# A change to a kernel

A Trainium2 kernel in raw Bass. Each change is traced through the code before it is run; then its result is given, and at the end why.

## The inputs

From the reference program:

~~~python
D_MODEL = 1024
BATCH = 1
SEQ = 256
DEPTH = 2
N_META = 16
D_MIX = D_MODEL
ATTN_WIDTH = D_MIX // 2
CONV_CH = D_MIX - ATTN_WIDTH
N_ATTN_HEADS = 4
V_HEAD_DIM = ATTN_WIDTH // N_ATTN_HEADS
HEAD_DIM = V_HEAD_DIM // 2
QK_WIDTH = N_ATTN_HEADS * 2 * HEAD_DIM
IN_WIDTH = 2 * QK_WIDTH + ATTN_WIDTH + 2 * CONV_CH
CONV_WIDTH = 31
D_FF = -(-8 * D_MODEL // (3 * 256)) * 256
ROPE_THETA = 10000.0
Q_BLOCK = 128
NORM_EPS = 1e-5
DEPTH_2 = 1
GDN_HEADS = 8
GDN_DK = 128
GDN_DV = 128
GDN_CONV = 4
GDN_CHUNK = 64
DIL_PATTERN = ((128, 1), (512, 4), (2048, 16))
DIL_HEADS_PER_GROUP = 4
DIL_HD = 128
DIL_BLOCK = 128
N_EXPERTS = 64
TOP_K = 8
N_GROUPS = 8
TOPK_GROUPS = 4
D_EXPERT = 256
D_SHARED = 256
ROUTE_SCALE = 2.5
MOE_TOKEN_BLOCK = 512
EPS = 1e-6
GDN_QK_W = GDN_HEADS * GDN_DK
GDN_V_W = GDN_HEADS * GDN_DV
N_DIL_GROUPS = len(DIL_PATTERN)
DIL_HEADS = N_DIL_GROUPS * DIL_HEADS_PER_GROUP
DIL_W = DIL_HEADS * DIL_HD
DIL_OUT_W = DIL_HEADS_PER_GROUP * DIL_HD
def setup_inputs(seed=0):
    out = dict(first_inputs(seed))
    for name, value in second_inputs(seed + 1).items():
        if name != "x":
            out[name + "_2"] = value
    return out
def setup_inputs(seed=0):
    import zlib
    import numpy as np
    out = dict(_drawn_inputs(seed))
    spreads = {}
    factors = {'gdn_norm_g_2': 3.454, 'dil_q_norm_g_2': 6.506, 'dil_k_norm_g_2': 4.086}
    for name, (base, spread) in spreads.items():
        noise = np.random.default_rng([zlib.crc32(name.encode()), seed]).standard_normal(out[name].shape)
        drawn = base * np.exp(spread * noise) if base else spread * noise
        out[name] = __import__('jax').numpy.asarray(drawn.astype(out[name].dtype))
    for name, factor in factors.items():
        out[name] = (out[name] * factor).astype(out[name].dtype)
    return out
~~~

## The kernel

This version passes the check below. Parts that the changes do not touch are left out, as marked.

~~~python
from contextlib import ExitStack
import math
import numpy as np
import concourse.bass as bass
from concourse import mybir
ALU = mybir.AluOpType
ACT = mybir.ActivationFunctionType
F32 = mybir.dt.float32
F32R = mybir.dt.float32r
I32 = mybir.dt.int32
BF16 = mybir.dt.bfloat16
AX_X = mybir.AxisListType.X
ds = bass.ds
P = 128
D = 1024
DC = D // P
# ... lines 17 to 30 left out
RING = 6
SLOT = 2048
IN_SLOTS, ADA_SLOTS, OUT_SLOTS, GU_SLOTS, DN_SLOTS = 10, 12, 4, FC, 12
OUT0 = IN_SLOTS + ADA_SLOTS
LAYER_SLOTS = OUT0 + OUT_SLOTS + GU_SLOTS + DN_SLOTS
assert LAYER_SLOTS % RING == 0
T = SEQ
# ... lines 38 to 41 left out
EXPERTS = 64
# ... lines 43 to 56 left out
RB0 = EX0 + 3
BS = 64
MAX_BLOCKS = (TOP * T + (BS - 1) * EXPERTS) // BS
NBLK = (MAX_BLOCKS + 1) // 2 * 2 + 2
FAR = 16384
QMIX, QFFN, QADA, QC, QCW, QGN, QDQ, QDK, QAL, QDT, QRB = np.cumsum([0, 8, 8, 48, 8, 96, 1, 1, 1, 1, 1]).tolist()
NPAR2 = QRB + EXPERTS
KD0, KD1, KLEV, KLOW, KUP = np.cumsum([0, 3 * 128, 3 * 256, 6 * 128, 128]).tolist()
NCST2 = KUP + 128
# ... lines 66 to 72 stand in the diff
    stream, xT, par1, consts, final_g, out = (args[k] for k in ("stream", "xT", "par1", "consts", "final_g", "out"))
    par2_d, consts2, w_ba_d, w_router_d = (args[k] for k in ("par2", "consts2", "w_ba", "w_router"))
    consts3_d = args["consts3"]
    NSLOT = stream.shape[0]
    TURNS = -(-NSLOT // RING)
    with ExitStack() as ctx:
        def sb(name, shape, dt=F32):
            return ctx.enter_context(nc.sbuf_tensor(name, shape, dt))
        rounded = {}
        with ExitStack() as over:
            upto = 0
            for name, o, *shape in OVERLAYS:
                if o > upto:
                    over.enter_context(nc.sbuf_tensor(f"before_{name}", [P, o - upto], F32))
                rounded[name] = over.enter_context(nc.sbuf_tensor(name, [P] + shape, F32R))
                upto = o + int(np.prod(shape))
        ring = sb("ring", [P, RING, SLOT])
# ... lines 90 to 93 left out
        ones, ident, rot = cst[:, 0:128], cst[:, 128:256], cst[:, 256:384]
# ... lines 95 to 142 left out
        ps = ctx.enter_context(nc.psum_tensor("ps", [P, 8, 512], F32))
# ... lines 144 to 148 left out
        lint = sb("lint", [1, NBLK + 1], I32)
        def region(o, *shape):
            n = int(np.prod(shape))
            v = big[:, o:o + n]
            names = "abcd"[:len(shape)]
            if len(shape) > 1:
                v = v.rearrange(f"p ({' '.join(names)}) -> p {' '.join(names)}", **dict(zip(names[:-1], shape[:-1])))
            return v
# ... lines 157 to 192 left out
        w_r = region(19584, DC, EXPERTS)
        cst3 = region(20096, NCST3)
        h2p = [region(1024 * i, D).bitcast(BF16).rearrange("p (t d) -> p t d", t=2) for i in range(3)]
        h2r = region(17664, 4, 512)
        yhi, ylo, STr = (rounded[n] for n in ("yhi", "ylo", "STr"))
# ... lines 198 to 206 stand in the diff
        E = region(8100, NBLK)
        posT = region(8200, T)
        pair_n = region(8456, 1)
        Pb = region(8500, 2, NBLK)
        Wb = region(8700, 2, NBLK)
        sel_T = region(8900, T)
        esil = region(9344, 512)
        hid = region(11392, 2, T)
# ... lines 215 to 220 left out
        def sem(name, per_layer=0):
            SEM[name] = ctx.enter_context(nc.semaphore(name))
            COUNT[name] = per_layer
            return SEM[name]
        loaded = sem("loaded")
        stepped = sem("stepped")
        out_done = sem("out_done")
        ring_full = [sem(f"ring_full{j}") for j in range(RING)]
        slot_done = sem("slot_done", LAYER_SLOTS)
# ... lines 230 to 271 left out
        gate_act = sem("gate_act", FC)
        hff_ready = sem("hff_ready", FC)
        at_part = sem("at_part", 4)
        chain_v = sem("chain_v")
# ... lines 276 to 282 stand in the diff
        padded = sem("padded")
        gemm_out = sem("gemm_out")
        msum = sem("msum")
        mroot = sem("mroot")
# ... lines 287 to 334 left out
        s_ready = sem("s_ready")
        ysq = sem("ysq")
        ysum = sem("ysum")
        yroot = sem("yroot")
# ... lines 339 to 361 stand in the diff
        hg_ready = sem("hg_ready")
        blk_silu = sem("blk_silu")
        blk_hid = sem("blk_hid")
        t_full = sem("t_full")
        t_out = sem("t_out")
        d_half = sem("d_half")
        yhi_ready = sem("yhi_ready")
        ylo_ready = sem("ylo_ready")
# ... lines 370 to 377 left out
        def W_alone(eng, name, value, l=0):
            W(eng, name, value, l)
            eng.sem_inc(stepped, 1)
# ... lines 381 to 383 left out
        def _(sp):
            sp.dma_start(h[:, :, :], xT).then_inc(loaded, 16)
            sp.dma_start(cst[:, :], consts).then_inc(loaded, 16)
            sp.dma_start(par_all[:, :, :], par1).then_inc(loaded, 16)
            sp.dma_start(fin_g[:, :], final_g).then_inc(loaded, 16)
            sp.dma_start(par2[:, :], par2_d).then_inc(loaded, 16)
            sp.dma_start(w_ba[:, :, :], w_ba_d).then_inc(loaded, 16)
            sp.dma_start(cs[:, :], par2_d[:, QC:QC + DC]).then_inc(loaded, 16)
            sp.dma_start(small[:, 40:48], par2_d[:, QC:QC + DC]).then_inc(loaded, 16)
            for j in range(RING):
                sp.dma_start(ring[:, j, :], stream[j, :, :]).then_inc(ring_full[j], 16)
            def refill(i, j):
                sp.wait_ge(slot_done, i - RING + 1)
                src = stream[i, :, :] if isinstance(i, int) else stream[ds(i, 1), :, :].rearrange("a p n -> (a p) n")
                sp.dma_start(ring[:, j, :], src).then_inc(ring_full[j], 16)
            with sp.Fori(1, RB0 // RING) as t:
                for j in range(RING):
                    refill(t * RING + j, j)
            for i in range(RB0 // RING * RING, RB0):
# ... lines 403 to 416 stand in the diff
        @block.tensor
        def _(pe):
            mm = nc.tensor.matmul
            def slot(s, turn0):
                pe.wait_ge(ring_full[s % RING], (turn0 + s // RING + 1) * 16)
                return ring[:, s % RING, :]
# ... lines 423 to 428 left out
            def pair(w, rhs, banks, order=range(DC), cols=L, wait=None, even=True):
# ... lines 430 to 437 left out
                m.then_inc(slot_done, 1)
            pe.wait_ge(loaded, LOADS)
            pe.wait_ge(cs_ready, 1)
            with pe.Fori(0, DEPTH) as l:
# ... lines 442 to 446 left out
                mm(ps[:, 6, 0:2], ones[0:HD, :], small[0:HD, 0:2], start=True, stop=True).then_inc(lam_sum, 1)
# ... lines 448 to 504 left out
                def modulate(u):
# ... lines 506 to 511 left out
                    m.then_inc(slot_done, 1)
# ... lines 513 to 788 left out
            for b in range(4):
                pe.wait_ge(ysq, b + 1)
                mm(ps[:, 4 + b, :], ones, MA_sq[:, b, :], start=True, stop=True).then_inc(ysum, 1)
            pe.wait_ge(gemm_out, UP0)
            for m_ in range(2):
# ... lines 794 to 798 left out
                m.then_inc(slot_done, 1)
            for j in range(4):
# ... lines 801 to 808 left out
                m.then_inc(slot_done, 1)
            for j in range(4):
                w = slot(B2 + OUT2 + j, 0).rearrange("p (k n c) -> p k n c", k=8, n=2)
                for n in range(2):
                    for k in range(DC):
                        if j == 0 and n == 0 and k % 2 == 0:
                            pe.wait_ge(merged, k // 2 + 1)
                        m = mm(ps[:, j, n * T:(n + 1) * T], w[:, k, n, :], sga[:, k, :], start=k == 0, stop=k == DC - 1)
                m.then_inc(slot_done, 1)
            token_sums(2)
            pe.wait_ge(loaded2, 32)
            for t in range(2):
                for k in range(DC):
                    pe.wait_ge(hm_ready, DC + k + 1)
                    m = mm(ps[:, 6, t * EXPERTS:(t + 1) * EXPERTS], hm[:, k, t * P:(t + 1) * P], w_r[:, k, :],
                           start=k == 0, stop=k == DC - 1)
            m.then_inc(sc_full, 1)
            for g in range(4):
                for i in range(4):
                    k = 4 * (g % 2) + i
                    m = nc.tensor.transpose(ps[:, (4, 7, 2, 3)[g], i * P:(i + 1) * P],
                                            hm[:, k, (g // 2) * P:(g // 2 + 1) * P], ident)
                m.then_inc(tm_full, 1)
            ET, EJ = divmod(EX0, RING)
            for b in range(2):
                w = slot(EJ + b, ET).rearrange("p (k n c) -> p k n c", k=8, n=2)
                for n in range(2):
# ... lines 836 to 842 stand in the diff
                nc.tensor.transpose(ps[0:EXPERTS, 6, t * P:(t + 1) * P], rt[:, 8 + t, 0:EXPERTS], ident)
            for t in range(2):
                m = nc.tensor.transpose(ps[0:EXPERTS, 6, T + t * P:T + (t + 1) * P],
                                        rt[:, 10, t * EXPERTS:(t + 1) * EXPERTS], ident)
            m.then_inc(ct_full, 1)
# ... lines 848 to 854 stand in the diff
                    for f_ in range(2):
                        m = mm(ps[:, 4 + 2 * t + half, :], hid[:, f_, t * P:(t + 1) * P], w_sh[:, f_, half * 512:(half + 1) * 512],
# ... lines 857 to 878 stand in the diff
                            m = mm(ps[:, 1, k * BS:(k + 1) * BS], part[:, t, k * P:(k + 1) * P], Sr[:, t, :],
                                   start=t + i == 0, stop=t + i == 3)
                m.then_inc(g_full, 1)
            def turn_places(b):
                for t in range(2):
                    mm(ps[0:BS, 0, t * P:(t + 1) * P], Sr[:, t, :], ident_r, start=True, stop=True)
                for t in range(2):
                    m = mm(ps[0:BS, 0, T:T + 1], SW[:, t, :], ones[:, 0:1], start=t == 0, stop=t == 1)
                m.then_inc(t_full, 1)
            def scatter(q, last=False):
                for t in range(2):
                    for half in range(2):
                        for i, part in enumerate((yhi, ylo)):
                            m = mm(ps[:, 4 + 2 * t + half, :], STr[0:BS, 1 - q, t * P:(t + 1) * P],
                                   part[0:BS, half * 512:(half + 1) * 512], start=False, stop=last and i == 1,
                                   skip_group_check=True)
                        if last:
                            m.then_inc(acc_full, 1)
            pe.wait_ge(tm_lo, 8)
            gather(0)
            pe.wait_ge(zero_ready, 1)
# ... lines 900 to 929 stand in the diff
            pe.wait_ge(acc_out, 4)
            for k in range(DC):
                for t in range(2):
                    m = nc.tensor.transpose(ps[:, k // 2, (k % 2) * T + t * P:(k % 2) * T + (t + 1) * P],
                                            acc_sb[:, t, k * P:(k + 1) * P], ident)
# ... lines 935 to 937 left out
        def _(act):
# ... lines 939 to 943 left out
            def root_of_mean(l, which, eps):
                W(act, "norm_sum", which + 1, l)
                f(root[:, 0, :], ps[:, 7, 0:L], ACT.Sqrt, bias=eps, scale=1.0 / D).then_inc(norm_root, 1)
            act.wait_ge(loaded, LOADS)
            act.wait_ge(zeroed, 4)
            f(cs[:, :], small[:, 40:48], ACT.Silu).then_inc(cs_ready, 1)
            with act.Fori(0, DEPTH) as l:
                def slot_out(s):
                    act.wait_ge(slot_done, l * LAYER_SLOTS + s + 1)
# ... lines 953 to 963 left out
                for j in range(8):
                    chunk_out(8 + j)
                    f(raw[:, j, :], ps[:, j % 4, 0:L], ACT.Copy).then_inc(raw_ready, 1)
                for j in range(HEADS + 2):
                    if j < HEADS:
                        chunk_out(16 + j)
                        f(vT[:, j, :], ps[:, j % 4, 0:L], ACT.Copy).then_inc(vT_ready, 1)
                    if j >= 2:
# ... lines 972 to 974 left out
                        f(V[:, 0:2, i, :], bank[:, 0:2, :], ACT.Copy).then_inc(v_ready, 1)
                        f(V[0:META, 2, i, :], bank[0:META, 2, :], ACT.Copy).then_inc(v_ready, 1)
# ... lines 977 to 979 left out
                f(root[:, 1, :], ps[:, 1, 0:L], ACT.Sqrt, bias=small[:, 60:61], scale=1.0 / (CC * P)).then_inc(var_root, 1)
                W(act, "xn_ready", 1, l)
                for c in range(CC):
                    g, b = par[:, PLG + c:PLG + c + 1], par[:, PLB + c:PLB + c + 1]
                    f(lnv[:, c, :], xc[:, c, :], ACT.Identity, bias=b, scale=g).then_inc(ln_act, 1)
                    f(lns[:, c, :], xc[:, c, :], ACT.Sigmoid, bias=b, scale=g).then_inc(ln_act, 1)
# ... lines 986 to 1007 left out
                def copy_out(head):
                    W(act, "o_full", head + 1, l)
                    f(oraw[:, head, :], ps[:, 2 + head % 2, 0:L], ACT.Copy).then_inc(o_copied, 1)
                    f(mod[:, ds(l * 24 + 6 * head, 6)], ps[:, 2 + head % 2, L:L + 6], ACT.Copy).then_inc(o_copied, 1)
# ... lines 1012 to 1021 left out
                f(root[:, :, :], ps[:, 4:8, 0:L], ACT.Sqrt, bias=small[:, 60:61], scale=1.0 / P).then_inc(sub_root, 1)
                squares(l, 1, lambda g: 1 + 4 * g + 4)
                root_of_mean(l, 1, small[:, 60:61])
                def silu_gate(i, q, need):
                    act.wait_ge(slot_done, l * LAYER_SLOTS + OUT0 + OUT_SLOTS + 1 + i)
                    if need is not None:
                        W(act, "hff_ready", need, l)
                    f(sgu[:, q, :], ps[:, 2 * q, 0:L], ACT.Silu).then_inc(gate_act, 1)
# ... lines 1030 to 1037 left out
            def token_squares(which, need):
# ... lines 1039 to 1042 left out
                f(root[:, 0, 0:T], ps[:, 7, 0:T], ACT.Sqrt, bias=e2, scale=1.0 / D).then_inc(norm_root, 1)
# ... lines 1044 to 1048 left out
            act.dma_start(c2, consts2).then_inc(loaded2, 16)
            shift(0, 0)
            def landed(i):
                act.wait_ge(slot_done, B2 + i + 1)
            def head_root(j, scale):
# ... lines 1054 to 1056 left out
                f(root2[:, j % 2, :], ps[:, 2, :], ACT.Sqrt, bias=e2, scale=scale).then_inc(mroot, 1)
            def turned_out(full, value, bank, dest, a0, done):
                act.wait_ge(full, value)
                src = ps[:, bank, :].rearrange("p (a t e) -> p a t e", a=2, t=2)
                f(dest[:, :, a0:a0 + 2, :].rearrange("p t a e -> p a t e"), src, ACT.Copy).then_inc(done, 1)
            for i in range(DIL_SLOTS):
                landed(i)
                if i < 12:
                    f(dqk[:, 2 * i:2 * i + 2, :].rearrange("p a b -> p (a b)"), ps[:, i % 2, :], ACT.Copy).then_inc(chain_a, 1)
                    f(sqd[:, i % 2, :], ps[:, i % 2, :], ACT.Square).then_inc(gemm_out, 1)
                else:
                    f(vst[:, i % 2].rearrange("p a b -> p (a b)"), ps[:, i % 2, :], ACT.Copy).then_inc(gemm_out, 1)
# ... lines 1069 to 1085 left out
            def dil_exps(d):
# ... lines 1087 to 1092 left out
                f(tiny[:, o + 8:o + 11], tiny[:, o:o + 3], ACT.Exp, scale=-1.0, bias=tiny[:, o + 3:o + 4]).then_inc(dexp, 1)
            def dil_probs_out(d):
# ... lines 1095 to 1098 left out
                f(dst[:, :, 0:t + 1, :], src[:, :, 0:t + 1, :], ACT.Copy).then_inc(dpt_ready, 1)
            def dil_y_out(d):
                hs, t = divmod(d, 2)
                act.wait_ge(do_full, d + 1)
                f(yb[:, hs, t * P:(t + 1) * P], ps[:, 6, 0:P], ACT.Copy).then_inc(yb_ready, 1)
            act.wait_ge(padded, 1)
            for n in range(14):
                if n < 12:
# ... lines 1107 to 1109 left out
                    f(gpad[:, n % 2, :, 3:], ps[:, n % 2, :].rearrange("p (a b) -> p a b", a=2), ACT.Copy).then_inc(gemm_out, 1)
# ... lines 1111 to 1118 left out
                if n < 12:
                    act.wait_ge(gconv, n + 1)
                    dst = gq[:, 2 * n:2 * n + 2, :] if n < 4 else gk[:, 2 * n - 8:2 * n - 6, :] if n < 8 else vst[:, n % 2]
                    f(dst, gacc[:, n % 2], ACT.Silu).then_inc(gsilu, 1)
# ... lines 1123 to 1135 left out
            f(GB[:, :, :].rearrange("p a b -> p (a b)"), flat[:, 4 * 512:8 * 512], ACT.Copy).then_inc(gb_out, 1)
            f(tiny[:, 32:64], ps[:, 3, 0:32], ACT.Copy).then_inc(gb_out, 1)
# ... lines 1138 to 1145 left out
            for m_ in range(24):
# ... lines 1147 to 1149 left out
                f(Wts[:, m_ % 2].rearrange("p a b -> p (a b)"), ps[:, 2 + 3 * (m_ % 2), :], ACT.Copy).then_inc(wt_copied, 1)
# ... lines 1151 to 1159 left out
                f(dst.rearrange("p a b -> p (a b)"), ps[:, (GATE0 + j) % 2, :], ACT.Sigmoid).then_inc(gemm_out, 1)
            for c in range(4):
                gate_out(2 * c)
                act.wait_ge(oc_full, c + 1)
                f(yo[:, :, c * CHUNK:(c + 1) * CHUNK], ps[:, 4 + c % 2, :].rearrange("p (a b) -> p a b", a=GH), ACT.Copy)\
# ... lines 1165 to 1171 stand in the diff
                f(MA_sq[:, b, :], yo[:, 2 * b:2 * b + 2, :].rearrange("p a b -> p (a b)"), ACT.Square).then_inc(ysq, 1)
            for b in range(4):
                act.wait_ge(ysum, b + 1)
                f(MB_rt[:, b, :], ps[:, 4 + b, :], ACT.Sqrt, bias=e2, scale=1.0 / P).then_inc(yroot, 1)
# ... lines 1176 to 1179 left out
            for g in range(4):
                act.wait_ge(tm_full, g + 1)
                f(h2p[0][:, g // 2, (g % 2) * 512:(g % 2 + 1) * 512], ps[:, (4, 7, 2, 3)[g], :], ACT.Copy).then_inc(tm_hi, 1)
            for g in range(4):
                act.wait_ge(tm_lo, g + 1)
                f(h2p[1][:, g // 2, (g % 2) * 512:(g % 2 + 1) * 512], h2r[:, g, :], ACT.Copy).then_inc(tm_hi, 1)
            act.wait_ge(slot_done, EX0 + 1)
            f(esil, ps[:, 0, :], ACT.Silu).then_inc(sh_silu, 1)
            act.wait_ge(ct_full, 1)
# ... lines 1189 to 1218 stand in the diff
        @block.vector
        def _(dve):
            v = nc.vector
            class Chain:
# ... lines 1223 to 1242 left out
            with dve.Fori(0, DEPTH) as l:
                Chain.base, Chain.n = l * CHAIN, 0
                dve.wait_ge(h_added, l * COUNT["h_added"] + 1)
                v.tensor_copy(par[:, :], par_all[:, ds(l, 1), :].rearrange("p a n -> p (a n)")).then_inc(par_ready, 1)
# ... lines 1247 to 1262 left out
                for c in range(CC):
                    W(dve, "glu_sig", c + 1, l)
                    v.scalar_tensor_tensor(zpad[:, c, PAD:], ps[:, 2 * (c % 2), 0:L], par[:, PBG + c:PBG + c + 1],
                                           sgl[:, c, :], ALU.add, ALU.mult).then_inc(glu_done, 1)
                    W(dve, "glu_done", c + 1, l)
                    convolve(20)
                for j in range(8):
# ... lines 1270 to 1274 left out
                    v.tensor_tensor(qk[:, j, :], rt1[:, j % 2, :], rt2[:, j % 2, :], ALU.add).then_inc(qk_ready, 1)
# ... lines 1276 to 1301 left out
                def difference(u):
# ... lines 1303 to 1313 left out
                    v.scalar_tensor_tensor(A[0:rows, u % 2, 0:keys], Pr[0:rows, u % 2, 0, 0:keys], small[0:rows, o:o + 1],
                                           Pt[0:rows, u % 2, 0:keys], ALU.mult, ALU.add).then_inc(a_ready, 1)
# ... lines 1316 to 1330 left out
                for n in range(DC):
                    if n % 2 == 0:
                        W(dve, "even_full", IN_SLOTS + n // 2 + 1, l)
                    else:
                        dve.wait_ge(slot_done, l * LAYER_SLOTS + OUT0 + n // 2 + 1)
                    v.tensor_tensor(h[:, n, :], h[:, n, :], ps[:, n % 4, 0:L], ALU.add).then_inc(h_added, 1)
# ... lines 1337 to 1343 left out
                for half in range(2):
                    dve.wait_ge(slot_done, l * LAYER_SLOTS + OUT0 + OUT_SLOTS + GU_SLOTS + 6 * half + 6)
# ... lines 1346 to 1378 left out
            dve.wait_ge(loaded2, 16)
# ... lines 1380 to 1439 left out
            v.tensor_scalar(R(1), g8[0:GH, 3, :], 1.0, None, ALU.add).then_inc(gate_v1, 1)
# ... lines 1441 to 1464 left out
            for p in range(2):
                v.tensor_tensor(MA[:, p], MA[:, p], col(32, p), ALU.add).then_inc(d_built, 1)
            for p in range(2):
                link(v.tensor_tensor(MB[:, p], up, GB[:, :, p * P:(p + 1) * P], ALU.add))
            for p in range(2):
                v.tensor_tensor(MB[:, p], MB[:, p], col(32, p), ALU.subtract).then_inc(d_built, 1)
# ... lines 1471 to 1514 left out
            for c in range(4):
                p, r = c // 2, slice(CHUNK * (c % 2), CHUNK * (c % 2) + CHUNK)
                dve.wait_ge(vn_full, c + 1)
                v.tensor_tensor(vn[r, :, :].rearrange("p a b -> p (a b)"), MA[r, p, :, :].rearrange("p a b -> p (a b)"),
                                flat[r, 1024:2048], ALU.subtract).then_inc(vn_ready, 1)
# ... lines 1520 to 1532 left out
            for m_ in range(2):
                dve.wait_ge(slot_done, B2 + UP0 + m_ + 1)
# ... lines 1535 to 1537 left out
            for j in range(4):
                dve.wait_ge(slot_done, B2 + UP0 + 2 + j + 1)
                d = sga[:, 2 * j:2 * j + 2, :].rearrange("p a b -> p (a b)")
                link(v.tensor_tensor(d, d, ps[:, 4 + j, :], ALU.mult))
                v.tensor_tensor(d, d, sgb[:, 2 * j:2 * j + 2, :].rearrange("p a b -> p (a b)"), ALU.add).then_inc(merged, 1)
            for j in range(4):
                dve.wait_ge(slot_done, B2 + OUT2 + j + 1)
                for n in range(2):
                    c = 2 * j + n
                    v.scalar_tensor_tensor(x[:, c, :], ps[:, j, n * T:(n + 1) * T], mod[:, 16 + c:17 + c], x[:, c, :],
                                           ALU.mult, ALU.add).then_inc(x_ready, 1)
# ... lines 1549 to 1556 left out
            v.tensor_copy(ident_r, ident).then_inc(zero_ready, 1)
# ... lines 1558 to 1593 left out
            for g in range(4):
                dve.wait_ge(tm_hi, g + 1)
                o = slice((g % 2) * 512, (g % 2 + 1) * 512)
                v.tensor_tensor(h2r[:, g, :], ps[:, (4, 7, 2, 3)[g], :], h2p[0][:, g // 2, o], ALU.subtract).then_inc(tm_lo, 1)
            for g in range(4):
                dve.wait_ge(tm_hi, 4 + g + 1)
                o = slice((g % 2) * 512, (g % 2 + 1) * 512)
# ... lines 1601 to 1621 stand in the diff
            far = cst3[:, KFAR:KFAR + NBLK].rearrange("p (a b) -> p a b", a=1).to_broadcast([P, 2, NBLK])
            v.tensor_tensor(Pb[:, :, :], ps[:, 3, 0:2 * NBLK].rearrange("p (a b) -> p a b", a=2), far, ALU.subtract)
            link(v.tensor_copy(Wb[:, :, :], ps[:, 3, 2 * NBLK:4 * NBLK].rearrange("p (a b) -> p a b", a=2)))
            def places(b):
                c = slice(b, b + 1) if isinstance(b, int) else ds(b, 1)
                for t in range(2):
                    v.tensor_scalar(Sr[:, t, :], cst3[:, KSLOT:KSLOT + BS], Pb[:, t, c], None, ALU.is_equal)
                for t in range(2):
# ... lines 1630 to 1636 stand in the diff
            dve.wait_ge(count_ready, 2)
            pairs = dve.value_load(lint[0:1, NBLK:NBLK + 1], min_val=1, max_val=NBLK // 2 - 1)
            with dve.Fori(0, pairs) as t:
# ... lines 1640 to 1654 stand in the diff
            for c in range(DC):
                if c % 2 == 0:
                    dve.wait_ge(y_full, c // 2 + 1)
                v.scalar_tensor_tensor(x[:, c, :], flat[:, c * T:(c + 1) * T], mod[:, 40 + c:41 + c], x[:, c, :],
                                       ALU.mult, ALU.add).then_inc(x_ready, 1)
        @block.gpsimd
        def _(pool):
# ... lines 1662 to 1666 left out
            tt = nc.gpsimd.tensor_tensor
# ... lines 1668 to 1687 left out
            pool.wait_ge(loaded2, 16)
            for m_ in range(24):
# ... lines 1690 to 1692 left out
                if m_ >= 2:
                    pool.wait_ge(wt_full, m_ - 1)
                tt(Ms[:, m_ % 2], MA[:, b // 2, 4 * (b % 2):4 * (b % 2) + 4, :], lev[s_], ALU.mult).then_inc(m_ready, 1)
                if m_ % 4 == 3 and m_ // 4 < 4:
# ... lines 1697 to 1702 stand in the diff
def first_block_stream(x):
    parts = []
    for l in range(DEPTH):
        w = x["w_in"][l]
        pairs = [(12 + c, 16 + c) for c in range(4)] + [(2 * i, 2 * i + 1) for i in range(6)]
        parts += chunk_pairs(w, pairs)
# ... lines 1709 to 1712 left out
        for half in range(2):
# ... lines 1714 to 1761 left out
    before = (i < np.arange(P)[None, :]) * 1.0
# ... lines 1763 to 1766 left out
def second_block_stream(x):
# ... lines 1768 to 1771 left out
    pairs = lambda n: [(2 * i, 2 * i + 1) for i in range(n)]
# ... lines 1773 to 1809 left out
def kernel(**inputs):
# ... lines 1811 to 1814 left out
    args = {n[3:]: nc.dram_tensor(n, a.shape, F32, kind="ExternalInput").ap() for n, a in arrays.items()}
    args["out"] = nc.dram_tensor("out_xT", (P, DC, T), F32, kind="ExternalOutput").ap()
# ... lines 1817 to 1819 left out
~~~

## The check

Each version is built for the chip and then run in the instruction-level simulator with its race detector on. The run must end, and the outputs must be finite and agree with the reference within bounds. A version can fail by a data race, a semaphore race, a deadlock, NaN or inf, wrong values, a read of memory that it has not written, or a refusal by the build. The simulator fills memory that was never written with NaN and refuses most reads of bytes that still belong to an earlier tile. The race detector takes semaphore waits and drains, with what follows from them, as order. Queue order serves between TensorE's matmuls and transposes, except in the row-tile case below; on another engine it does not order a compute instruction's write after an earlier compute instruction's read, whatever the distance. It also counts as data races, when nothing orders them, two engines on one PSUM bank and 32-partition quadrant, reads included; two matmuls from different row tiles of one tiling mode into one bank and quadrant; and two Pool instructions in which different Q7 cores both read or both write the same 16 partitions, the cores being counted from each operand's start partition. A wait on an engine's compute instruction covers its earlier compute instructions. Most reads of SBUF or PSUM bytes last written under another tensor's name are refused, padding included.

## Change 1, to the kernel above

~~~diff
--- before.py
+++ after.py
@@ -66,7 +66,11 @@
 KR0, KR1, KB, KFAR, KSLOT, KTHR, KE3 = np.cumsum([0, T, T, NBLK, NBLK, BS, T // BS]).tolist()
 NCST3 = KE3 + 1
 BIG0 = RING * SLOT + 2 * DC * L
-OVERLAYS = [("yhi", BIG0 + 4096, D), ("ylo", BIG0 + 5120, D), ("STr", BIG0 + 6272, 2, T)]
+OVERLAYS = [(f"wlo{j}", j * SLOT, SLOT) for j in range(RING)] + [
+    ("yhi", BIG0 + 4096, D), ("ylo", BIG0 + 5120, D), ("STr", BIG0 + 6272, 2, T),
+    ("whi0", BIG0 + 21104, SLOT), ("whi1", BIG0 + 21104 + SLOT, SLOT), ("whi2", BIG0 + 21104 + 2 * SLOT, SLOT),
+    ("hghi", BIG0 + 27304, DC, BS), ("hglo", BIG0 + 27816, DC, BS),
+    ("hThi", BIG0 + 28840, 2, BS), ("hTlo", BIG0 + 28968, 2, BS)]
 PN1, PBG, PCW, PCB, PLG, PLB, PSG, PN2, PLAM, PLI, PLO = np.cumsum([0, 8, 8, CC * TAPS, CC, CC, CC, 1, 8, 4, 1]).tolist()
 NPAR = PLO + 1
 def build(nc, args, dbg=None):
@@ -198,9 +202,12 @@
         Sr = region(6144, BS).bitcast(BF16).rearrange("p (t s) -> p t s", t=2)
         ident_r = region(6784, P // 2).bitcast(BF16)
         SW = region(6912, 2, BS)
-        hg = region(7040, DC, BS)
-        gsil = region(7552, 2 * BS)
-        hidb = region(7680, 2, BS)
+        whi = [rounded[f"whi{r}"] for r in range(3)]
+        wlo = [rounded[f"wlo{j}"] for j in range(RING)]
+        hghi, hglo = rounded["hghi"], rounded["hglo"]
+        gsil = region(28328, T)
+        hidt = region(28584, T)
+        hThi, hTlo = rounded["hThi"], rounded["hTlo"]
         wsc = region(7808, 2)
         nE, thr_hit, nblk, base, end, cpos = (region(7820 + 4 * i, 4) for i in range(6))
         E1 = region(8000, NBLK)
@@ -276,7 +283,6 @@
         chain_a = sem("chain_a")
         cs_ready = sem("cs_ready")
         x_ready = sem("x_ready")
-        mod_ready = sem("mod_ready")
         hm_scaled = sem("hm_scaled")
         hm_ready = sem("hm_ready")
         loaded2 = sem("loaded2")
@@ -339,23 +345,25 @@
         ya_ready = sem("ya_ready")
         up_out = sem("up_out")
         merged = sem("merged")
-        out_add = sem("out_add")
         sc_full = sem("sc_full")
         sc_ready = sem("sc_ready")
         comb_ready = sem("comb_ready")
         ct_full = sem("ct_full")
         ct_out = sem("ct_out")
+        whi_ready = sem("whi_ready")
+        wlo_ready = sem("wlo_ready")
+        wlo_down = sem("wlo_down")
+        hglo_ready = sem("hglo_ready")
+        th_full = sem("th_full")
+        thi_ready = sem("thi_ready")
+        tlo_ready = sem("tlo_ready")
         tm_full = sem("tm_full")
         tm_hi = sem("tm_hi")
         tm_lo = sem("tm_lo")
-        loaded3 = sem("loaded3")
         zero_ready = sem("zero_ready")
         sh_silu = sem("sh_silu")
-        sh_hid = sem("sh_hid")
-        nblk_ready = sem("nblk_ready")
-        base_full = sem("base_full")
-        list_ready = sem("list_ready")
-        list_full = sem("list_full")
+        route_full = sem("route_full")
+        route_ready = sem("route_ready")
         count_ready = sem("count_ready")
         place_ready = sem("place_ready")
         g_full = sem("g_full")
@@ -403,14 +411,17 @@
                 refill(i, i % RING)
             sp.wait_ge(count_ready, 2)
             pairs = sp.value_load(lint[0:1, NBLK:NBLK + 1], min_val=1, max_val=NBLK // 2 - 1)
+            def load_block(t, q):
+                first = sp.value_load(lint[0:1, ds(2 * t + q, 1)], min_val=RB0, max_val=NSLOT - 3)
+                for r in range(3):
+                    sp.wait_ge(slot_done, 6 * t + RB0 + 3 * q + r - RING + 1)
+                    sp.dma_start(ring[:, (RB0 + 3 * q + r) % RING, :],
+                                 stream[ds(first + r, 1), :, :].rearrange("a p n -> (a p) n"))\
+                        .then_inc(ring_full[(RB0 + 3 * q + r) % RING], 16)
             with sp.Fori(0, pairs) as t:
                 for q in range(2):
-                    first = sp.value_load(lint[0:1, ds(2 * t + q, 1)], min_val=RB0, max_val=NSLOT - 3)
-                    for r in range(3):
-                        sp.wait_ge(slot_done, 6 * t + RB0 + 3 * q + r - RING + 1)
-                        sp.dma_start(ring[:, (RB0 + 3 * q + r) % RING, :],
-                                     stream[ds(first + r, 1), :, :].rearrange("a p n -> (a p) n"))\
-                            .then_inc(ring_full[(RB0 + 3 * q + r) % RING], 16)
+                    load_block(t, q)
+            load_block(pairs, 0)
             sp.wait_ge(x_ready, 24)
             sp.dma_start(out, x).then_inc(out_done, 16)
             sp.wait_ge(out_done, 16)
@@ -836,7 +847,7 @@
                     for k in range(DC):
                         m = mm(ps[:, b, n * T:(n + 1) * T], w[:, k, n, :], hm[:, k, :], start=k == 0, stop=k == DC - 1)
                 m.then_inc(slot_done, 1)
-            pe.wait_ge(loaded3, 16)
+            pe.wait_ge(loaded2, 48)
             pe.wait_ge(comb_ready, 2)
             pe.wait_ge(tm_lo, 4)
             for t in range(2):
@@ -848,7 +859,7 @@
             for t in range(2):
                 m = mm(ps[0:EXPERTS, 3, 0:T], rt[:, 10, t * EXPERTS:(t + 1) * EXPERTS],
                        cst3[:, KR0 + t * T:KR0 + (t + 1) * T], start=t == 0, stop=t == 1)
-            pe.wait_ge(sh_hid, 1)
+            pe.wait_ge(zero_ready, 2)
             w_sh = slot(EJ + 2, ET).rearrange("p (f n) -> p f n", f=2)
             def shared_down(t):
                 for half in range(2):
@@ -857,22 +868,23 @@
                                start=f_ == 0, stop=False, skip_group_check=True)
                 return m
             shared_down(0)
-            pe.wait_ge(nblk_ready, 1)
+            pe.wait_ge(route_ready, 1)
             mm(ps[0:EXPERTS, 2, 0:1], cst3[0:EXPERTS, KR0:KR0 + EXPERTS], nblk[0:EXPERTS, 0:1], start=True, stop=True)\
-                .then_inc(base_full, 1)
+                .then_inc(route_full, 1)
             pe.wait_ge(ct_out, 2)
             shared_down(1).then_inc(slot_done, 1)
-            pe.wait_ge(list_ready, 1)
+            pe.wait_ge(route_ready, 2)
             for t in range(2):
                 mm(ps[:, 3, t * NBLK:(t + 1) * NBLK], posT[0:EXPERTS, t * P:(t + 1) * P], E[0:EXPERTS, :], start=True, stop=True)
             for t in range(2):
                 mm(ps[:, 3, (2 + t) * NBLK:(3 + t) * NBLK], combT[0:EXPERTS, t * P:(t + 1) * P], E[0:EXPERTS, :],
                    start=True, stop=True)
             mm(ps[0:1, 3, 4 * NBLK:5 * NBLK], cst3[0:EXPERTS, KE3:KE3 + 1], E[0:EXPERTS, :], start=True, stop=True)
-            mm(ps[0:1, 2, 0:NBLK], ones[0:EXPERTS, 0:1], E[0:EXPERTS, :], start=True, stop=True).then_inc(list_full, 1)
+            mm(ps[0:1, 2, 0:NBLK], ones[0:EXPERTS, 0:1], E[0:EXPERTS, :], start=True, stop=True).then_inc(route_full, 1)
             def gather(b):
                 pe.wait_ge(place_ready, b + 1)
-                pe.wait_ge(hg_ready, b) if not isinstance(b, int) else None
+                if not isinstance(b, int):
+                    pe.wait_ge(hglo_ready, b)
                 for k in range(DC):
                     for t in range(2):
                         for i, part in enumerate(h2p):
@@ -900,30 +912,37 @@
             turn_places(0)
             pe.wait_ge(count_ready, 2)
             pairs = pe.value_load(lint[0:1, NBLK:NBLK + 1], min_val=1, max_val=NBLK // 2 - 1)
-            RT = RB0 // RING
             with pe.Fori(0, pairs) as tt_:
                 for q in range(2):
                     b = 2 * tt_ + q
                     s0 = RB0 % RING + 3 * q
-                    pe.wait_ge(hg_ready, b + 1)
+                    pe.wait_ge(hglo_ready, b + 1)
                     pe.wait_ge(t_out, b + 1)
                     for r in range(2):
-                        w = slot(s0 + r, tt_ + RT).rearrange("p (k n c) -> p k n c", k=8, n=2)
-                        for n in range(2):
-                            for k in range(DC):
-                                m = mm(ps[:, 0, (2 * r + n) * BS:(2 * r + n + 1) * BS], w[:, k, n, :], hg[:, k, :],
-                                       start=k == 0, stop=k == DC - 1)
+                        pe.wait_ge(wlo_ready, 2 * b + r + 1)
+                        w2 = [w.rearrange("p (k n) -> p k n", k=DC) for w in (whi[r][:, :], wlo[(s0 + r) % RING][:, :])]
+                        for k in range(DC):
+                            for i, (a, w) in enumerate(((hghi, w2[0]), (hghi, w2[1]), (hglo, w2[0]))):
+                                m = mm(ps[0:BS, 0, r * T:(r + 1) * T], a[:, k, :], w[:, k, :],
+                                       start=k + i == 0, stop=k == DC - 1 and i == 2)
                         m.then_inc(slot_done, 1)
                     gather(b + 1)
                     pe.wait_ge(ylo_ready, 2 * b + 2)
+                    pe.wait_ge(blk_hid, b + 1)
+                    for f_ in range(2):
+                        m = nc.tensor.transpose(ps[:, 2, f_ * BS:(f_ + 1) * BS], hidt[0:BS, f_ * P:(f_ + 1) * P], ident[0:BS, 0:BS])
+                    m.then_inc(th_full, 1)
                     scatter(q)
-                    pe.wait_ge(blk_hid, b + 1)
                     turn_places(b + 1)
-                    w = slot(s0 + 2, tt_ + RT).rearrange("p (f n) -> p f n", f=2)
+                    pe.wait_ge(wlo_down, b + 1)
+                    pe.wait_ge(tlo_ready, b + 1)
+                    w2 = [w.rearrange("p (f n) -> p f n", f=2) for w in (whi[2][:, :], wlo[(s0 + 2) % RING][:, :])]
                     for half in range(2):
+                        o = slice(half * 512, (half + 1) * 512)
                         for f_ in range(2):
-                            m = mm(ps[0:BS, 2 + half, :], hidb[:, f_, :], w[:, f_, half * 512:(half + 1) * 512],
-                                   start=f_ == 0, stop=f_ == 1)
+                            for i, (a, w) in enumerate(((hThi, w2[0]), (hThi, w2[1]), (hTlo, w2[0]))):
+                                m = mm(ps[0:BS, 2 + half, :], a[:, f_, :], w[:, f_, o],
+                                       start=f_ + i == 0, stop=f_ == 1 and i == 2)
                         m.then_inc(slot_done if half else d_half, 1)
             pe.wait_ge(ylo_ready, 4 * pairs + 2)
             scatter(0, last=True)
@@ -1165,7 +1184,7 @@
                     .then_inc(oc_out, 1)
                 gate_out(2 * c + 1)
             act.dma_start(w_r, w_router_d).then_inc(loaded2, 16)
-            act.dma_start(cst3, consts3_d).then_inc(loaded3, 16)
+            act.dma_start(cst3, consts3_d).then_inc(loaded2, 16)
             act.wait_ge(oc_out, 4)
             act.wait_ge(vn_ready, 4)
             for b in range(4):
@@ -1189,30 +1208,41 @@
             f(combT[0:EXPERTS, :], ps[0:EXPERTS, 6, 0:T], ACT.Copy).then_inc(ct_out, 1)
             f(sel_T[0:EXPERTS, :], ps[0:EXPERTS, 6, T:2 * T], ACT.Copy).then_inc(ct_out, 1)
             def tokens_out():
-                f(hg.rearrange("p a b -> p (a b)"), ps[:, 1, :], ACT.Copy).then_inc(hg_ready, 1)
+                f(hghi[:, :, :].rearrange("p a b -> p (a b)"), ps[:, 1, :], ACT.Copy).then_inc(hg_ready, 1)
             def places_out(q):
                 f(STr[0:BS, q, :], ps[0:BS, 0, 0:T], ACT.Copy)
                 f(wsc[0:BS, q:q + 1], ps[0:BS, 0, T:T + 1], ACT.Copy).then_inc(t_out, 1)
+            def split_weights(t, q, r):
+                s = RB0 % RING + 3 * q + r
+                act.wait_ge(ring_full[s % RING], (t + RB0 // RING + s // RING + 1) * 16)
+                f(whi[r][:, :], ring[:, s % RING, :], ACT.Copy).then_inc(whi_ready, 1)
             act.wait_ge(g_full, 1)
             tokens_out()
             act.wait_ge(t_full, 1)
             places_out(0)
+            for r in range(3):
+                split_weights(0, 0, r)
             act.wait_ge(count_ready, 2)
             pairs = act.value_load(lint[0:1, NBLK:NBLK + 1], min_val=1, max_val=NBLK // 2 - 1)
             with act.Fori(0, pairs) as t:
                 for q in range(2):
                     b = 2 * t + q
                     s0 = 6 * t + RB0 + 3 * q
+                    n = (t, 1) if q == 0 else (t + 1, 0)
                     act.wait_ge(slot_done, s0 + 2)
-                    f(gsil, ps[:, 0, 0:2 * BS], ACT.Silu).then_inc(blk_silu, 1)
-                    act.wait_ge(g_full, b + 2)
+                    f(gsil[0:BS, :], ps[0:BS, 0, 0:T], ACT.Silu).then_inc(blk_silu, 1)
+                    split_weights(*n, 0)
+                    act.wait_ge(th_full, b + 1)
+                    f(hThi[:, :, :].rearrange("p a b -> p (a b)"), ps[:, 2, 0:2 * BS], ACT.Copy).then_inc(thi_ready, 1)
                     tokens_out()
                     act.wait_ge(t_full, b + 2)
                     places_out(1 - q)
+                    split_weights(*n, 1)
                     act.wait_ge(d_half, b + 1)
-                    f(yhi[0:BS, 0:512], ps[0:BS, 2, :], ACT.Copy, scale=wsc[0:BS, q:q + 1]).then_inc(yhi_ready, 1)
+                    f(yhi[0:BS, 0:512], ps[0:BS, 2, :], ACT.Copy).then_inc(yhi_ready, 1)
                     act.wait_ge(slot_done, s0 + 3)
-                    f(yhi[0:BS, 512:1024], ps[0:BS, 3, :], ACT.Copy, scale=wsc[0:BS, q:q + 1]).then_inc(yhi_ready, 1)
+                    f(yhi[0:BS, 512:1024], ps[0:BS, 3, :], ACT.Copy).then_inc(yhi_ready, 1)
+                    split_weights(*n, 2)
             for g in range(2):
                 act.wait_ge(acc_full, g + 1)
                 f(acc_sb[:, 0, g * 512:(g + 1) * 512], ps[:, 4 + g, :], ACT.Copy).then_inc(acc_out, 1)
@@ -1601,21 +1631,21 @@
                 v.tensor_tensor(h2p[2][:, g // 2, o], h2r[:, g, :], h2p[1][:, g // 2, o], ALU.subtract).then_inc(tm_lo, 1)
             dve.wait_ge(slot_done, EX0 + 2)
             dve.wait_ge(sh_silu, 1)
-            v.tensor_tensor(hid[:, :, :].rearrange("p a b -> p (a b)"), esil, ps[:, 1, :], ALU.mult).then_inc(sh_hid, 1)
+            v.tensor_tensor(hid[:, :, :].rearrange("p a b -> p (a b)"), esil, ps[:, 1, :], ALU.mult).then_inc(zero_ready, 1)
             X = slice(0, EXPERTS)
             dve.wait_ge(ct_out, 2)
             link(v.tensor_reduce(nE[X, 0:1], sel_T[X, :], AX_X, ALU.add))
             link(v.tensor_scalar(thr_hit[X, 0:4], cst3[X, KTHR:KTHR + 4], nE[X, 0:1], None, ALU.is_lt))
-            v.tensor_reduce(nblk[X, 0:1], thr_hit[X, 0:4], AX_X, ALU.add).then_inc(nblk_ready, 1)
-            dve.wait_ge(nblk_ready, 1)
-            dve.wait_ge(base_full, 1)
+            v.tensor_reduce(nblk[X, 0:1], thr_hit[X, 0:4], AX_X, ALU.add).then_inc(route_ready, 1)
+            dve.wait_ge(route_ready, 1)
+            dve.wait_ge(route_full, 1)
             link(v.tensor_copy(base[X, 0:1], ps[X, 2, 0:1]))
             link(v.tensor_tensor(end[X, 0:1], base[X, 0:1], nblk[X, 0:1], ALU.add))
             link(v.tensor_scalar(cpos[X, 0:1], base[X, 0:1], float(BS), float(FAR), ALU.mult, ALU.add))
             link(v.tensor_scalar(E1[X, :], cst3[X, KB:KB + NBLK], base[X, 0:1], None, ALU.is_ge))
             link(v.scalar_tensor_tensor(E[X, :], cst3[X, KB:KB + NBLK], end[X, 0:1], E1[X, :], ALU.is_lt, ALU.mult))
-            v.scalar_tensor_tensor(posT[X, :], ps[X, 3, 0:T], cpos[X, 0:1], sel_T[X, :], ALU.add, ALU.mult).then_inc(list_ready, 1)
-            dve.wait_ge(list_full, 1)
+            v.scalar_tensor_tensor(posT[X, :], ps[X, 3, 0:T], cpos[X, 0:1], sel_T[X, :], ALU.add, ALU.mult).then_inc(route_ready, 1)
+            dve.wait_ge(route_full, 2)
             v.tensor_scalar(lint[0:1, 0:NBLK], ps[0:1, 3, 4 * NBLK:5 * NBLK], float(RB0), None, ALU.add).then_inc(count_ready, 1)
             link(v.tensor_reduce(pair_n[0:1, :], ps[0:1, 2, 0:NBLK:2], AX_X, ALU.add))
             v.tensor_copy(lint[0:1, NBLK:NBLK + 1], pair_n[0:1, :]).then_inc(count_ready, 1)
@@ -1630,7 +1660,18 @@
                     m = v.tensor_scalar(SW[:, t, :], cst3[:, KSLOT:KSLOT + BS], Pb[:, t, c], Wb[:, t, c],
                                         ALU.is_equal, ALU.mult)
                 m.then_inc(place_ready, 1)
+            def rest_of_weights(b, q, r):
+                dve.wait_ge(whi_ready, 3 * b + r + 1)
+                j = (RB0 + 3 * q + r) % RING
+                v.tensor_tensor(wlo[j][:, :], ring[:, j, :], whi[r][:, :], ALU.subtract).then_inc(wlo_ready, 1)
+            def rest_of_tokens(b):
+                dve.wait_ge(hg_ready, b + 1)
+                v.tensor_tensor(hglo[:, :, :].rearrange("p a b -> p (a b)"), ps[:, 1, :], hghi[:, :, :].rearrange("p a b -> p (a b)"),
+                                ALU.subtract).then_inc(hglo_ready, 1)
             places(0)
+            rest_of_tokens(0)
+            for r in range(2):
+                rest_of_weights(0, 0, r)
             dve.wait_ge(t_full, 1)
             places(1)
             v.memset(rt[0:1, 15, 0:8], 0.0).then_inc(ylo_ready, 2)
@@ -1640,15 +1681,20 @@
                 for q in range(2):
                     b = 2 * t + q
                     dve.wait_ge(blk_silu, b + 1)
-                    v.tensor_tensor(hidb[:, :, :].rearrange("p a b -> p (a b)"), gsil, ps[:, 0, 2 * BS:4 * BS], ALU.mult)\
-                        .then_inc(blk_hid, 1)
+                    v.scalar_tensor_tensor(hidt[0:BS, :], gsil[0:BS, :], wsc[0:BS, q:q + 1], ps[0:BS, 0, T:2 * T],
+                                           ALU.mult, ALU.mult).then_inc(blk_hid, 1)
+                    rest_of_weights(b + 1, 1 - q, 0)
+                    dve.wait_ge(thi_ready, b + 1)
+                    v.tensor_tensor(hTlo[:, :, :].rearrange("p a b -> p (a b)"), ps[:, 2, 0:2 * BS],
+                                    hThi[:, :, :].rearrange("p a b -> p (a b)"), ALU.subtract).then_inc(tlo_ready, 1)
+                    rest_of_tokens(b + 1)
                     dve.wait_ge(t_full, b + 2)
                     places(b + 2)
+                    rest_of_weights(b + 1, 1 - q, 1)
                     for half in range(2):
                         o = slice(half * 512, half * 512 + 512)
                         dve.wait_ge(yhi_ready, 2 * b + half + 1)
-                        v.scalar_tensor_tensor(ylo[0:BS, o], ps[0:BS, 2 + half, :], wsc[0:BS, q:q + 1], yhi[0:BS, o],
-                                               ALU.mult, ALU.subtract).then_inc(ylo_ready, 1)
+                        v.tensor_tensor(ylo[0:BS, o], ps[0:BS, 2 + half, :], yhi[0:BS, o], ALU.subtract).then_inc(ylo_ready, 1)
             for g in range(2, 4):
                 dve.wait_ge(acc_full, g + 1)
                 v.tensor_copy(acc_sb[:, 1, (g - 2) * 512:(g - 1) * 512], ps[:, 4 + g, :]).then_inc(acc_out, 1)
@@ -1697,6 +1743,16 @@
                     if m_ == 3:
                         pool.wait_ge(qk_full, 4)
                     scale_step(m_ // 4)
+            def rest_of_down(b, q):
+                pool.wait_ge(whi_ready, 3 * b + 3)
+                j = (RB0 + 3 * q + 2) % RING
+                tt(wlo[j][:, :], ring[:, j, :], whi[2][:, :], ALU.subtract).then_inc(wlo_down, 1)
+            rest_of_down(0, 0)
+            pool.wait_ge(count_ready, 2)
+            pairs = pool.value_load(lint[0:1, NBLK:NBLK + 1], min_val=1, max_val=NBLK // 2 - 1)
+            with pool.Fori(0, pairs) as t:
+                for q in range(2):
+                    rest_of_down(2 * t + q + 1, 1 - q)
 def chunk_pairs(w, order):
     v = w.reshape(DC, P, -1, P)
     return [v[:, :, list(pair), :].transpose(1, 0, 2, 3).reshape(1, P, SLOT) for pair in order]
~~~

### Trace

1. Inventory, in diff order.
 - OVERLAYS: adds `wlo0..5` at `j * SLOT`, `whi0..2`, `hghi/hglo`, `hThi/hTlo`.
 - Regions: drops `hg`, moves `gsil`, and replaces `hidb` with `hidt`.
 - Semaphores: drops `mod_ready`, `out_add`, `loaded3`, `sh_hid`, `nblk_ready`, `base_full`, `list_ready`, `list_full`. Adds seven for the split, plus `route_full` and `route_ready`.
 - SP: `load_block`, with an extra `load_block(pairs, 0)`.
 - PE: waits renamed (`loaded2` 48, `zero_ready` 2, `route_ready` 1 and 2). The up product becomes three-term into bank 0, transposes go into bank 2, and the down product is three-term in banks 2 and 3.
 - ACT: `cst3` DMA now increments `loaded2`; adds `split_weights` and the `hThi` copy; scaling is taken out of `yhi`.
 - DVE: `rest_of_weights`, `rest_of_tokens`, `hidt`, `hTlo`.
 - Pool: `rest_of_down`.

2. Layout. `ring` is the first tensor after the overlay scope closes, so `wlo{j}` lies exactly on `ring[:, j, :]`. `whi2` ends at 21104+6144 = 27248, below 27304. `hghi` runs to 27816, `hglo` to 28328, `gsil` to 28584, `hidt` to 28840, `hThi` to 28968 and `hTlo` to 29096. With T=256, MAX_BLOCKS = 6080//64 = 95, NBLK = 98 and NCST3 = 777, so `cst3` ends at 20873, below 21104. These do not overlap one another. The size of `big` and the earlier users of 21104 and up are left out.

3. Does the in-place split read under the right name? For each slot the DMA writes `ring`, ACT reads `ring` after `ring_full`, DVE or Pool reads `ring` after `whi_ready` and writes `wlo[j]`, and PE then reads `wlo`. The next access is a DMA write. Names match throughout. The subtraction is elementwise over identical addresses.

4. Slot reuse. Block b+2 slot r waits for `slot_done >= RB0+3(b+2)+r-5 = RB0+3b+r+1`, which is the matmul group that read that slot for block b. PE had waited on `wlo_ready` 2b+r+1 or `wlo_down` b+1, so the readers of `ring` are covered too.

5. Is `whi` overwritten early? `split_weights(*n, 0)` and `(…, 1)` follow `slot_done, s0 + 2`, after both up groups. `(…, 2)` follows `s0 + 3`, after the down product, and Pool's read is behind `wlo_down`. Counts: `whi_ready` is 3 per block in order r=0,1,2; DVE waits for 3b+r+1, Pool for 3b+3. These agree.

6. Start-up, for deadlock. ACT passes `g_full` 1, then `t_full` 1, which PE gives without any split value, because `gather(0)` skips `hglo_ready`. ACT then splits 0, 1, 2. DVE's `rest_of_tokens(0)` needs `hg_ready` 1, which comes from the first `tokens_out()`. SP's first block needs only slots before RB0. In the loop at b=0, PE needs `wlo_ready` 1 and 2 and `hglo_ready` 1, all issued in the prologue. On the last trip b+1 = 2*pairs, and `load_block(pairs, 0)` supplies it; lint index 2*pairs is at most 96, below 98. No cycle.

7. PSUM in the loop.
 - Bank 0: PE waits on `t_out`; ACT reads it; DVE reads after `blk_silu`; `turn_places` comes after `blk_hid`.
 - Bank 2: transposes come after `ylo_ready` 2b+2; ACT reads after `th_full`; DVE reads after `thi_ready`; the down matmul comes after `tlo_ready`.
 - Bank 1: `gather(b+1)` follows `hglo_ready` b+1. ACT reads after `th_full`, which PE issues after that gather. DVE reads after `hg_ready`.
 All accesses are paired.

8. `wsc[q]`: ACT writes it before `t_out`, and DVE reads it after the later `blk_silu`. The next write to that column is behind a `t_full` that follows `blk_hid`. `hghi` is rewritten only after `th_full`, later than the up matmuls. Both are ordered.

9. Operands. The new F32R tiles are written by ACT, DVE or Pool in that type. Pool touches SBUF only. Each matmul output is at most 512 columns in one bank, with `start` on the first term only. Legal as far as printed.

10. Merged semaphores. `route_ready` (DVE nblk = 1, posT = 2) and `route_full` (PE 1, 2) are each incremented by one engine in order, and each wait matches. `zero_ready` 2 follows the `ident_r` copy on the same engine, and a later wait for 1 remains true. Whether left-out lines also increment it is not shown.

11. Now `loaded2`. ACT issues `act.dma_start(w_r, w_router_d).then_inc(loaded2, 16)` and immediately `act.dma_start(cst3, consts3_d).then_inc(loaded2, 16)`. The earlier `consts2` load gave 16. PE still has `pe.wait_ge(loaded2, 32)` before reading `w_r` in the score matmuls. Before the change only `consts2` and `w_r` fed this semaphore by then, so 32 meant both had landed.

12. Which increments can make 32 now? 16 (`consts2`) plus any 16 out of the 32 that `w_r` and `cst3` post. Does the ACT queue order the two DMAs? The Trainium skill's DMA page says completion is not FIFO per issuing engine, and that two in-flight DMAs sharing one semaphore let a wait pass before the first has fully landed. So `cst3` can fill the count while part of `w_r` is missing.

13. Does another wait save it? PE's other waits before that read are `hm_ready` from the norm chain and `slot_done`. ACT never waits on `loaded2` between the two DMAs. Nothing printed orders the `cst3` increment after PE's wait for 32. The wait for 48 comes after the score matmuls and covers only `cst3` and later uses. The `w_r` read is therefore guarded by an ambiguous count.

14. Is the wait for 16 affected? DVE and Pool wait for 16 before work that ACT's `w_r` issue follows through `oc_full`, so that one stays unambiguous.

15. Weighing. The split pipeline closes everywhere it is printed. The fault is the shared `loaded2`: a wait for 32 with two unordered 16-increments pending. It exists on every schedule as a missing order, even if timing usually delivers `w_r` first. The forecast is a semaphore race, with a data race on `w_r` as the other possible label. What stays unseen is the total semaphore count and the former users of the `whi` area.

Verdict before the run: it fails with a semaphore race (chance of passing: 17 in 100).

### Result

The version failed with a semaphore race.

~~~text
SemaphoreRace: PE (I-3443) waits for semaphore $161 loaded2 >= 32, which can be met by Activation (I-4708) (incremented it to 32) and also by Activation (I-4709) (incremented it to 48): on hardware the wait may pass after either.
~~~

## Trying a fix

Steps 11 to 13 found it: PE (I-3443) is the wait `loaded2 >= 32` before `w_r` is read; Activation I-4708 and I-4709 are the adjacent `w_r` and `cst3` DMAs, now both on `loaded2`. Waiting for 48 counts all three loads and keeps the merged semaphore.

~~~diff
--- before.py
+++ after.py
@@ -828,5 +828,5 @@
                 m.then_inc(slot_done, 1)
             token_sums(2)
-            pe.wait_ge(loaded2, 32)
+            pe.wait_ge(loaded2, 48)
             for t in range(2):
                 for k in range(DC):
~~~

The printed loads give 16 + 16 + 16 = 48, so no subset meets the new wait and `w_r` has landed before the score matmuls. ACT issues `cst3` without waiting for PE in between, so no cycle arises; the waits for 16 keep their order. No semaphore is added. The remaining risk is a fault hidden behind this one in the split pipeline, or a left-out user of `loaded2` or of the `whi` area. Passing is the likelier outcome. Chance of passing: 76 in 100.

The patched version passed the check.

The pass confirms, in the simulator, that the wait for 48 removes the race and that no second fault shows; it was not run on a chip. The patch cures the fault, since all three loads must land before `w_r` is read. The score matmuls now also wait for `cst3`, which they do not read. The later `pe.wait_ge(loaded2, 48)` is now redundant and could go.

## Why change 1 failed

The message reports that the wait can pass after either increment, and the Trainium skill's DMA page gives the reason: completion is not FIFO per issuing engine, so two loads in flight on one semaphore can satisfy a wait before the first has fully landed. Before the change, the wait for 32 was protected because `cst3` incremented `loaded3`.

A chip could be harmed too: by that page, the score matmuls could read a partly loaded `w_r`, which would give wrong routing scores (not run).

The trace in hindsight. The forecast of a semaphore race was right, and by the real cause. Steps 11 to 13 decided it; steps 11 and 12 hold, and so does the conclusion of step 13. The list of PE's other waits in step 13 does not match the printed code: there PE posts `slot_done` and does not wait for it, and before that read it also waits on `ysq`, `gemm_out`, `merged` and the slots' `ring_full`. None of these counts the landing of `w_r` or `cst3`.

Recounting gives NBLK = 98, NCST3 = 777, `cst3` ending at 20873, `hTlo` ending at 29096, and a largest block index into `lint` of 2*48 = 96.

Steps 2, 10 and 15 rested in part on left-out lines (`big` and its earlier users, other `zero_ready` increments, the semaphore total), and said so. The failing run reported only the race. The patched version's pass settles, for the checker, those doubts and the closing of the block loop, since the patch leaves the layout, the semaphore list and the loop as they were.

To carry over. When an increment is moved onto a semaphore that is already in use, recheck every existing wait on it: a wait for at least a count is sound only if no increment that it does not count can fill the count in place of one that it does count, and none can if each is ordered after the wait, or after the increments that it does count.
